# A change to a kernel

A Trainium2 kernel in Tile. Each change is traced through the code before it is run; then its result is given, and at the end why.

## The inputs

From the reference program:

~~~python
D_MODEL = 1024
BATCH = 1
SEQ = 512
DEPTH = 2
HEAD_DIM = 64
N_HEADS_A = 8
N_HEADS_B = 8
N_KV_HEADS_B = 2
DILATED_BRANCHES = ((128, 1), (512, 4), (2048, 16))
WINDOW_B = 128
REL_BUCKETS = 32
REL_MAX_DIST = 1024
N_REL_HEADS = N_HEADS_A + N_HEADS_B
D_ATTN_IN = (3 * N_HEADS_A + N_HEADS_B + 2 * N_KV_HEADS_B) * HEAD_DIM
D_ATTN_OUT = (N_HEADS_A + N_HEADS_B) * HEAD_DIM
RWKV_HEAD = 64
RWKV_HEADS = D_MODEL // RWKV_HEAD
DECAY_LORA = 64
AAA_LORA = 64
GATE_LORA = 128
D_FF = 4 * D_MODEL
N_ATTN_LAYERS = (DEPTH + 1) // 2
N_RWKV_LAYERS = DEPTH // 2
NORM_EPS = 1e-6
GN_EPS = 64e-5
NEG_INF = -1e30
F32 = jnp.float32
DEPTH_2 = 1
PLE_DIM = 256
S5_WIDTH = 512
S5_GROUP = 16
S5_GROUPS = S5_WIDTH // S5_GROUP
S5_STATE = 64
S5_DT_MIN = 1e-3
S5_DT_MAX = 1e-1
LRU_WIDTH = 1280
LRU_HEADS = 10
LRU_HEAD_DIM = LRU_WIDTH // LRU_HEADS
LRU_C = 8.0
CONV_WIDTH = 4
IN_COLS = 2 * S5_WIDTH + 2 * LRU_WIDTH + 2 * D_MODEL
_drawn_inputs = setup_inputs
def setup_inputs(seed=0):
    out = dict(first_inputs(seed))
    for name, value in second_inputs(seed + 1).items():
        if name != "x":
            out[name + "_2"] = value
    return out
def setup_inputs(seed=0):
    import zlib
    import numpy as np
    out = dict(_drawn_inputs(seed))
    spreads = {}
    factors = {'attn_sink': 8.0,
     'rk_gn_b': 4.613,
     'rk_w1': 5.709,
     'rk_w2': 6.013,
     's5_a_re_2': 64.0,
     's5_a_im_2': 37.576,
     's5_log_dt_2': 45.056,
     's5_b_re_2': 52.864,
     's5_b_im_2': 54.632,
     's5_c_re_2': 52.768,
     's5_c_im_2': 51.952,
     'conv_b_2': 5.697,
     'lru_b_a_2': 44.761,
     'lru_b_x_2': 8.0,
     'g_post_2': 2.849}
    for name, (base, spread) in spreads.items():
        noise = np.random.default_rng([zlib.crc32(name.encode()), seed]).standard_normal(out[name].shape)
        drawn = base * np.exp(spread * noise) if base else spread * noise
        out[name] = __import__('jax').numpy.asarray(drawn.astype(out[name].dtype))
    for name, factor in factors.items():
        out[name] = (out[name] * factor).astype(out[name].dtype)
    return out
~~~

## The kernel

This version passes the check below. Parts that the changes do not touch are left out, as marked.

~~~python
import math
from contextlib import ExitStack
import numpy as np
import concourse.bass as bass
import concourse.tile as tile
from concourse import mybir
from concourse._compat import with_exitstack
from concourse.masks import make_identity
F32 = mybir.dt.float32
F32R = mybir.dt.float32r
AF = mybir.ActivationFunctionType
ALU = mybir.AluOpType
AX = mybir.AxisListType
PSUM = bass.MemoryType.PSUM
S = 512
D = 1024
NT = 4
KD = 8
class Net:
# ... lines 20 to 29 left out
    def weave(self, streams, slow=1.0):
        nc = self.nc
        seen = len(nc.cur_bb.bb.instructions)
        free, ready, last, used, cols, table = {}, {}, {}, [128], {}, [AF.Exp]
# ... lines 34 to 96 left out
        engine = lambda x: "PE" if callable(x[3]) else x[3] if isinstance(x[3], str) else x[3][0]
# ... lines 98 to 110 left out
    def pool(self, ctx, name, bufs=1, **k):
        return ctx.enter_context(self.tc.tile_pool(name=name, bufs=bufs, reuse_waits="tile", **k))
# ... lines 113 to 144 left out
    def rstd(self, x, n=D, eps=1e-6):
        nc = self.nc
        sq = self.nrm.tile([128, n], mybir.dt.bfloat16, name="sq", tag="sq", bufs=1)
        ss = self.nrm.tile([128, 1], F32, name="ss", tag="ss")
# ... lines 149 to 159 left out
        for half in range(2):
# ... lines 161 to 171 left out
        def tile(i):
            u = self.nrm.tile([128, D], F32, name="u", tag="u")
            r = self.rstd(h[i])
            self.nc.vector.scalar_tensor_tensor(out=u, in0=h[i], scalar=r, in1=gb, op0=ALU.mult, op1=ALU.mult)
            self.transpose_split(u, i, hi, lo)
# ... lines 177 to 276 left out
    def attention(self, h, g_pre, w_in, sink, w_out, rel_table, onehot, biasc, scratch, g_post):
# ... lines 278 to 280 left out
        with ExitStack() as c:
# ... lines 282 to 309 left out
            qs, ks, vs, tts, acc, oT, held = {}, {}, {}, {}, {}, {}, dict(w=0, mm=0, s=0, pt=0, close=0)
# ... lines 311 to 342 left out
                    t = tts[c, e] = sp.tile([128, 896], F32, name="tt", tag="tt", bufs=3)
                    nc.sync.dma_start(out=t[:, :n], in_=bass.AP(scratch.tensor, (2 * c + e) * 1024 + 384 - lo, [[1, 128], [1, n]]))
            def heads_q(c, p):
                t = at.tile([128, 2, S], F32R, name="qs", tag="qs", bufs=3)
                half = [slice(0, 64), slice(64, 128)]
# ... lines 348 to 356 left out
            def heads_k(p):
                t = at.tile([128, 2, 2, S], F32R, name="ks", tag="ks", bufs=3)
                half = [slice(0, 64), slice(64, 128)]
# ... lines 360 to 457 left out
            def unit(s):
                for m in range(s, 32, UNITS):
# ... lines 460 to 479 left out
                    for e in range(2):
                        yield DV, ps[e], tts[c, e]
                        if e == 0:
                            pr2 = (self.nrm.tile([128, D], F32, name="u", tag="u") if s else
                                   sp.tile([128, D], F32, name="pr", tag="pr", bufs=1))
                        pr = pr2[:, e * 512:(e + 1) * 512]
                        V.tensor_tensor_reduce(out=pr[:, :n], in0=ps[e][:, :n], in1=tts[c, e][:, o:o + n], scale=-1.0,
# ... lines 487 to 491 left out
                    for e in range(2):
                        yield AC, prs[e]
                        A.activation(out=prs[e][:, :n], in_=prs[e][:, :n], func=AF.Exp, scale=-1.0, bias=mn[:, i, e:e + 1],
# ... lines 495 to 518 left out
            def close():
                for c in range(8):
                    yield lambda: done[c] == 4
                    mn, den, pv = acc[c]
                    if c > 3:
                        es = small.tile([128, NT, 2], F32, name="es", tag="es", bufs=2)
                        yield DV, mn
                        V.tensor_tensor(out=es, in0=mn, in1=sk[:, 2 * c - 8:2 * c - 6].unsqueeze(1).to_broadcast([128, NT, 2]),
# ... lines 527 to 536 left out
                    V.tensor_copy(out=rb, in_=den.unsqueeze(3).to_broadcast([128, NT, 2, 64]))
# ... lines 538 to 550 left out
                    t = oT[c] = at.tile([128, 2, S], F32R, name=f"oT{c}", tag="qs", bufs=3) if c == 7 else \
                        sp.tile([128, 2, S], F32R, name=f"oT{c}", tag="va" if c > 4 else f"oT{c}", bufs=2 if c > 4 else 1)
# ... lines 553 to 556 left out
            outs = [at.tile([128, 2, D], F32, name="ao", tag="ks", bufs=3) for _ in range(2)]
# ... lines 558 to 594 left out
    def sincos_small(self, pool, th, n, tag):
# ... lines 596 to 621 left out
        sn, cs = t("sn"), t("cs")
        v.scalar_tensor_tensor(out=sn, in0=s, scalar=2.0, in1=c, op0=ALU.mult, op1=ALU.mult)
        v.scalar_tensor_tensor(out=cs, in0=s, scalar=-2.0, in1=s, op0=ALU.mult, op1=ALU.mult)
        v.tensor_scalar(out=cs, in0=cs, scalar1=1.0, scalar2=None, op0=ALU.add)
        return cs, sn
# ... lines 627 to 647 left out
    def s5_prep(self, keep, a_re, a_im, log_dt, b_re, b_im, c_re, c_im, s5_d, conv_w, conv_b, b_a, b_x, lam, ks_d, es_d, cs_d):
        nc, tc = self.nc, self.tc
        V, G = nc.vector, nc.gpsimd
        TT = lambda e, o, a, b, op: e.tensor_tensor(out=o, in0=a, in1=b, op=op)
        STT = lambda e, o, a, s, b, o0, o1: e.scalar_tensor_tensor(out=o, in0=a, scalar=s, in1=b, op0=o0, op1=o1)
        TS = lambda e, o, a, s1, s2, o0, o1: e.tensor_scalar(out=o, in0=a, scalar1=s1, scalar2=s2, op0=o0, op1=o1)
        M, AD, SU = ALU.mult, ALU.add, ALU.subtract
        k = {}
        with tc.tile_pool(name="s5e", bufs=1) as s5e:
# ... lines 657 to 696 left out
            V.tensor_copy(out=raw3[:, 2, :].rearrange("p (b n) -> p b n", b=2), in_=ld.unsqueeze(2).to_broadcast([16, 2, 64]))
# ... lines 698 to 701 left out
            for j, t in enumerate((lre, lim, ldt)):
# ... lines 703 to 709 left out
            cs, sn = self.sincos_small(s5e, th, 16, "q")
# ... lines 711 to 713 left out
            TT(V, pwr[:, :, 1], rho, cs, M)
            TT(V, pwi[:, :, 1], rho, sn, M)
# ... lines 716 to 737 left out
            pr = [(cs, sn)]
# ... lines 739 to 747 left out
            for j in range(4):
# ... lines 749 to 752 left out
                for lv in range(6):
                    m = 1 << lv
                    wr, wi = (t[:, ps4].unsqueeze(2).to_broadcast([128, 4, m]) for t in (pr[3 + lv][0], nwi[lv]))
                    self.cmul(G, s5e, er[:, :, m:2 * m], ei[:, :, m:2 * m], er[:, :, 0:m], ei[:, :, 0:m], wr, wi, [4, m], "et")
                for n, t in enumerate((er, ei)):
# ... lines 758 to 765 left out
            self.cmul(V, s5e, bbr, bbi, bb[0], bb[1], zr.unsqueeze(2).to_broadcast([128, 16, 16]),
                      zi.unsqueeze(2).to_broadcast([128, 16, 16]), [16, 16], "cm", tags=("tA", "tB"))
# ... lines 768 to 779 left out
            for j in range(4):
                for hp in range(2):
                    pr_ = slice(4 * j + 2 * hp, 4 * j + 2 * hp + 2)
                    b = lambda t, ax, m: t.unsqueeze(ax).to_broadcast([128, 2, m, 16])
# ... lines 784 to 789 left out
                    for n, t in enumerate((wr, wi)):
# ... lines 791 to 795 left out
                        nc.sync.dma_start(out=cs_d[j, :, n, 0, 256 * hp:256 * hp + 256], in_=wT)
                        nc.sync.dma_start(out=cs_d[j, :, n, 1, 288 * hp:288 * hp + 288], in_=t.rearrange("p a b c -> p (a b c)"))
                    for hf in range(2):
                        kp = self.pt.tile([16, 2, 128], F32, name="ptr", tag="ptr")
                        for g in range(2):
                            for n, (b_, w_) in enumerate(((bbr, wr), (bbi, wi))):
                                r0 = slice(64 * hf, 64 * hf + 64)
                                nc.tensor.matmul(kp[:, g, :], lhsT=b_[r0, 4 * j + 2 * hp + g, :],
                                                 rhs=w_[r0, g, 0:8].rearrange("p a b -> p (a b)"), start=(n == 0), stop=(n == 1))
                        V.tensor_copy(out=kt[:, :, 128:256], in_=kp)
                        nc.sync.dma_start(out=ks_d[8 * j + 4 * hp:8 * j + 4 * hp + 4].rearrange("(a b) c x -> b c a x", b=2)[hf], in_=kt)
        return k
    def block2(self, h_src, kp, p, g_pre, w_in, w_glu, w_bs, w_a, w_x, w_bl, w_out, g_post, w_ple, w_gate,
               us_d, ks_d, ys_d, es_d, cs_d, h, before, out):
        nc, tc = self.nc, self.tc
        V, G, A = nc.vector, nc.gpsimd, nc.scalar
        TT = lambda e, o, a, b, op: e.tensor_tensor(out=o, in0=a, in1=b, op=op)
# ... lines 813 to 815 left out
        M, AD, SU = ALU.mult, ALU.add, ALU.subtract
        PE, AC, DV, PO = "PE", "Activation", "DVE", "Pool"
# ... lines 818 to 832 left out
        with ExitStack() as c0:
            yp = self.pool(c0, "yp")
            col, hb, nsp4 = kp["col"], kp["hb"], kp["nsp4"]
            half = lambda nm, t=F32: yp.tile([128, S], t, name=nm, tag=nm)
            xs = [half(f"ys0{j}") for j in range(4)]
            yl, ys = {}, {}
            sl = [yp.tile([128, S], F32, name=f"sl{k}") for k in range(4)]
            with ExitStack() as c2:
# ... lines 841 to 864 left out
                def project():
                    ps = [self.bank() for _ in range(4)]
                    halves = [self.products(ps[j], wt[j], u, 2) for j in range(4)]
                    for j, x in enumerate(halves + halves):
                        yield PE, *wt[j % 4], *u
                        next(x)
                    for n, (kind, k) in enumerate(order):
                        if n < 4:
                            pm = ps[n]
                            yield AC, pm
                        else:
                            yield lambda: n in wt and (kind != "x" or k < RING or (kind, k - RING) in did)
                            wh, wl = wt[n]
                            pm = self.bank()
                            yield PE, wh, wl, pm
                            for kk in range(KD):
                                self.mm3(pm, (wh[:, kk, :], wl[:, kk, :]), (u[0][:, kk, :], u[1][:, kk, :]), kk == 0, kk == KD - 1)
                                if kk % 4 == 3:
                                    yield (PE,) if kk == 3 else (AC, pm)
                        cnt["w"] += 1
                        if kind == "s":
                            ACT(xs[k], pm, AF.Copy)
                            yield DV, pm
                            xp = s5.tile([128, 8, 64], F32, name="xp", tag="tC")
                            V.tensor_copy(out=xp, in_=pm.rearrange("p (q t) -> p t q", t=8))
                            nc.sync.dma_start(out=us_d[k * 128:(k + 1) * 128, :], in_=xp.rearrange("p t q -> p (t q)"))
                        elif kind == "x":
                            t = lp.tile([128, 3 + S], F32, name="xt", tag="xt", bufs=RING)
                            G.memset(t[:, 0:3], 0.0)
                            ACT(t[:, 3:], pm, AF.Copy)
                        else:
                            t = sl[k] if kind == "h" else half(f"yl0{k}")
                            ACT(t, pm, AF.Tanh, scale=0.5)
                            yield DV, t
                            STT(V, t, t, 1.0, pm, AD, M)
                        got[kind, k] = None if kind == "s" else t
                def s5_core():
                    f2 = lambda t: t.rearrange("p a q -> p (a q)")
                    nxt = {}
                    def load(nm, j, *sh):
                        if j == 4:
                            return
                        t = nxt[nm] = s5.tile([128] + list(sh), F32, name=nm, tag=nm)
# ... lines 908 to 917 left out
                    for nm, *sh in (WT, EE, TZ, WO):
                        load(nm, 0, *sh)
                    yield lambda: ("s", 3) in got
                    for j in range(4):
# ... lines 922 to 944 left out
                        V.tensor_copy(out=rt, in_=kp["rho8"][:, ps4].unsqueeze(2).to_broadcast([128, 4, 64]))
# ... lines 946 to 996 left out
                        ys[j] = [half(f"ys{n}{j}", F32R) for n in range(2)]
                        ACT(ys[j][0], yj, AF.Copy, scale=0.5)
                        yield DV, ys[j][0]
                        STT(V, ys[j][1], yj, 0.5, ys[j][0].bitcast(F32), M, SU)
                ths = {}
                def lru(s):
                    T = lambda nm, w=S: lp.tile([128, w], F32, name=nm, tag=f"{nm}{s}")
                    for k in range(s, 10, 2):
# ... lines 1005 to 1026 left out
                        th_, ti, w_ = th2[:, s, :], T("ti"), half(f"yl1{k}")
                        ACT(th_, pa, AF.Tanh, scale=0.5, bias=hb[:, k:k + 1])
                        yield AC, th_
                        ACT(w_, th_, AF.Exp, scale=nsp4[:, k:k + 1], bias=nsp4[:, k:k + 1])
                        yield AC, th_
                        ACT(th_, th_, AF.Tanh, scale=nsp4[:, k:k + 1], bias=nsp4[:, k:k + 1])
                        yield AC, px
                        ACT(ti, px, AF.Tanh, scale=0.5, bias=hb[:, 10 + k:11 + k])
# ... lines 1035 to 1041 left out
                        if ("sq", k ^ 1) in did:
                            yield AC, th2
                            ACT(th2, th2, AF.Sqrt, scale=-0.25)
# ... lines 1045 to 1054 left out
                        yl[k] = [half(f"yl{n}{k}", F32R) for n in range(2)]
# ... lines 1056 to 1059 left out
            with ExitStack() as c2:
# ... lines 1061 to 1063 left out
                def mmk(pm, w, src, ks, first, last):
                    for n, k in enumerate(ks):
                        self.mm3(pm, (w[0][:, n, :], w[1][:, n, :]), src[k],
                                 first and n == 0, last and n == len(ks) - 1)
                kc = lambda w, c, n: w[0:n * 128, c * 128:(c + 1) * 128].rearrange("(k p) c -> p k c", p=128)
                for k in range(4):
                    wh, wl = self.chunk(kc(w_glu, 4 + k, 4), kc(w_glu, k, 4))
                    pb = self.bank()
                    mmk(pb, (wh, wl), ys, range(4), True, True)
                    tb = gp.tile([128, S], F32, name="tb", tag="tb")
                    ACT(tb, pb, AF.Tanh, scale=0.5)
                    STT(V, tb, tb, 1.0, sl[k], AD, M)
                    pa = self.bank()
                    mmk(pa, (wh[:, 4:8], wl[:, 4:8]), ys, range(4), True, True)
                    TT(V, tb, pa, tb, M)
                    ACT(yg[k][0], tb, AF.Copy, scale=0.25)
                    STT(V, yg[k][1], tb, 0.25, yg[k][0].bitcast(F32), M, SU)
                for k in range(8):
# ... lines 1082 to 1084 left out
                    for n in range(2):
                        def ev(pm, n=n):
                            t_[n] = gp.tile([128, S], F32, name=f"tg{n}", tag=f"tg{n}")
                            ACT(t_[n], pm, AF.Tanh, scale=0.5)
# ... lines 1089 to 1099 left out
                for k in range(8):
                    ACT(mh[:, k, :], mg[k], AF.Copy, scale=0.5)
                    STT(V, ml[:, k, :], mg[k], 0.5, mh[:, k, :].bitcast(F32), M, SU)
            with ExitStack() as c3:
# ... lines 1104 to 1107 left out
                for ch in range(2):
                    ws = [self.chunk(w_out[j * 256:(j + 1) * 256, ch * 512:(ch + 1) * 512].rearrange("(k p) c -> p k c", p=128))
                          for j in range(4)]
                    for i in range(NT):
                        pm = self.bank()
                        t = slice(i * 128, (i + 1) * 128)
                        for k in range(8):
                            wh, wl = ws[k // 2]
                            self.mm3(pm, (mh[:, k, t], ml[:, k, t]), (wh[:, k % 2, :], wl[:, k % 2, :]), k == 0, k == 7)
                        V.tensor_copy(out=outs[i][:, ch * 512:(ch + 1) * 512], in_=pm)
# ... lines 1118 to 1136 left out
                for ch in range(2):
# ... lines 1138 to 1140 left out
                    for i in range(NT):
                        t = slice(i * 128, (i + 1) * 128)
                        pm = self.bank()
                        for k in range(8):
                            wh, wl = ws[k // 2]
                            self.mm3(pm, (xh[:, k, t], xl[:, k, t]), (wh[:, k % 2, :], wl[:, k % 2, :]), k == 0, k == 7)
# ... lines 1147 to 1150 left out
                        ACT(t_, pm, AF.Tanh, scale=0.5)
# ... lines 1152 to 1159 left out
    def rwkv(self, g_pre, mu_p, mu_n, w_r, w_k, w_v, w_o, k_k, k_a, r_k, gn_w, gn_b, w0, w1, w2, a0, a1, a2,
             g1, g2, g_post, rkv_d, y_d, nd_d, xd_d, masks, h, h_d, before, after):
        nc, tc = self.nc, self.tc
        V, G = nc.vector, nc.gpsimd
        TT = lambda e, o, a, b, op: e.tensor_tensor(out=o, in0=a, in1=b, op=op)
# ... lines 1165 to 1167 left out
        MM = lambda o, l, r, a, b: nc.tensor.matmul(o, lhsT=l, rhs=r, start=a, stop=b)
        M, AD, SU, BY = ALU.mult, ALU.add, ALU.subtract, ALU.bypass
# ... lines 1170 to 1174 left out
        def tile(i):
            nc.sync.dma_start(out=h_d[i * 128:(i + 1) * 128, :], in_=h[i])
            ui = self.nrm.tile([128, D], F32, name="u", tag="u")
            rs = self.rstd(h[i])
            STT(V, ui, h[i], rs, g_in, M, M)
            for half in range(2):
                p = self.pt.tile([128, 4, 128], F32, name="ptr", tag="ptr")
                for q in range(4):
                    k = half * 4 + q
                    nc.tensor.transpose(p[:, q, :], ui[:, k * 128:(k + 1) * 128], self.ident)
                uo = u[:, half * 4:half * 4 + 4, 1 + i * 128:1 + (i + 1) * 128]
                if half:
                    V.tensor_copy(out=uo, in_=p)
                else:
                    ACT(uo, p, AF.Copy)
        yield tile
        with ExitStack() as c0:
            prm = self.pool(c0, "rprm", side="right")
            with ExitStack() as c1:
# ... lines 1194 to 1196 left out
                for n, lst in enumerate(((("mp", mu_p, 48), ("mn", mu_n, 48)),
# ... lines 1198 to 1227 left out
            for hp in range(2):
                hs = slice(64 * hp, 64 * hp + 64)
# ... lines 1230 to 1232 left out
            with ExitStack() as c1:
                mxp, tmp = self.pool(c1, "mxp", 12), self.pool(c1, "mtmp", 3)
                def mix(c):
                    res = []
                    for k in range(KD):
                        m = mxp.tile([128, 2, S], F32R, name="mx", tag="mx")
                        t = tmp.tile([128, S], F32, name="mt", tag="mt")
                        ACT(t, u[:, k, 1:S + 1], AF.Copy, scale=c0v[:, c * 8 + k:c * 8 + k + 1])
# ... lines 1241 to 1251 left out
                def lora1(w, mx, func, dst, scale=1.0, post=False):
                    wt = self.chunk2(w) if w.shape[-1] == 64 else None
                    def ev(p):
                        ACT(dst, p, func, scale=scale)
# ... lines 1256 to 1266 left out
                for j, (w, c, f) in enumerate(((w1, 1, AF.Tanh), (a1, 4, AF.Copy))):
                    t = tmp.tile([128, S], F32, name="lt", tag="lt", bufs=2)
                    th = tmp.tile([128, S], F32R, name="lth", tag="lth", bufs=2)
                    lora1(w, mix(c), f, t)
                    ACT(th, t, AF.Copy)
                    for d in range(2):
                        hs = slice(64 * d, 64 * d + 64)
                        V.tensor_copy(out=lhl[0:64, d, j], in_=th[hs])
                        TT(V, lhl[64:128, d, j], t[hs], th[hs].bitcast(F32), SU)
                big(w_v, 2, mix(3))
                big(w_r, 0, mix(0))
                xg = mix(5)
                for d in range(2):
                    lora1(g1[d], xg, AF.Tanh, lg[d], 0.5, True)
            before.close()
            with ExitStack() as c1:
# ... lines 1283 to 1301 stand in the diff
                TQ = lambda: T2("tmq", 3)[:, :S]
                H = lambda i: slice(64 * i, 64 * i + 64)
                Q = lambda i: slice(32 * i, 32 * i + 32)
                c64 = lambda t: t[:, :S].rearrange("p (c t) -> p c t", t=64)
                c65 = lambda t: t.rearrange("p (c t) -> p c t", t=65)
                flat = lambda t: t.rearrange("p a b -> p (a b)")
                chunk_of = lambda n: (n, 7 - n)
                rows = lambda p: slice(p * 128, (p + 1) * 128)
                PE, AC, DV, PO = "PE", "Activation", "DVE", "Pool"
                sts = [{} for _ in range(8)]
                done = dict(merge=0, lora=0, tail=0, early=0, bk=0, pre=0, inverse=0, mid=0, post=0, step=0)
                done["side", 0] = done["side", 1] = 0
                selr = sh.tile([128, 16], F32, name="selr")
                for p in range(8):
                    TS(V, selr[:, 2 * p:2 * p + 2], sel2, col("rk", p), None, M, BY)
                def head_bcast(r, t):
                    yield AC, r
                    ACT(t.rearrange("p (a b) -> p a b", b=64), r.unsqueeze(2).to_broadcast([128, 8, 64]), AF.Copy)
# ... lines 1320 to 1324 left out
                def front(p, st):
                    yield lambda: done["lora"] >= 4 * p
                    w = ld.tile([128, 2, 2, 128], F32, name="w", tag="w")
                    for e in range(2):
                        nc.sync.dma_start(out=w[H(e), :, 0, :], in_=w2[:, :, rows(p)].rearrange("d l c -> l d c"))
                        nc.sync.dma_start(out=w[H(e), :, 1, :], in_=a2[:, :, rows(p)].rearrange("d l c -> l d c"))
# ... lines 1331 to 1337 left out
                    k, r = (ld.tile([128, S], F32, name=n, tag=n, bufs=1) for n in "kr")
# ... lines 1339 to 1343 left out
                    ACT(kk, k, AF.Copy, scale=col("kk", p))
# ... lines 1345 to 1348 left out
                    for i in range(16):
                        MM(b[Q(i % 4), i // 4 * 2:i // 4 * 2 + 2], t[:, i * 32:i * 32 + 32], sel2, True, True)
                    yield DV, b
                    rn = stp.tile([128, 8], F32, name="rn", tag="rn")
                    TS(V, rn, b[:, 0:8], 1e-24, None, ALU.max, BY)
                    yield PO, rn
                    TT(G, rn, rn, self.mhalf.to_broadcast([128, 8]), ALU.pow)
# ... lines 1356 to 1359 left out
                def half(p, st, d):
                    yield lambda: "w" in st
                    wh, wl = st["w"]
                    l, P, ta, kd = (T2(f"{n}{d}", 1) for n in "lPtk")
                    l3, ta, kd = c65(l)[:, :, 1:65], ta[:, :S], kd[:, :S]
                    def lora(j):
                        b = bank()
                        MM(b, wh[:, d, j], lhl[:, d, j], True, False)
                        MM(b, wl[:, d, j], lhl[:, d, j], False, True)
                        done["lora"] += 1
                        return b
                    def tanh(j, o, b):
                        ACT(o, b, AF.Tanh, scale=0.5, bias=hwa[:, j * 16 + d * 8 + p:j * 16 + d * 8 + p + 1])
# ... lines 1373 to 1375 left out
                    G.memset(c65(l)[:, :, 0:1], 0.0)
                    yield AC, b
                    tanh(0, l3, c64(b))
# ... lines 1379 to 1383 left out
                    tanh(1, ta, b)
                    yield DV, l
                    V.tensor_tensor_scan(out=P, data0=cm, data1=l, initial=0.0, op0=M, op1=AD)
                    yield AC, ta
                    ACT(kd, ta, AF.Identity, scale=hka[:, p:p + 1], bias=omk[:, p:p + 1])
                    yield AC, ta
                    ACT(ta, ta, AF.Identity, scale=self.mhalf, bias=self.mhalf)
                    ez, ex = l, P
                    yield AC, P
                    ACT(ez, P, AF.Exp, scale=-KAP if d else KAP)
                    yield AC, P
                    ACT(ex, P, AF.Exp, scale=KAP if d else -KAP)
                    yield lambda: "kk" in st
                    k, r, kk = st["k"], st["r"], st["kk"]
                    yield PO, kd, k
                    TT(G, kd, kd, k, M)
                    yield PO, ta, kk
                    TT(G, ta, ta, kk, M)
# ... lines 1402 to 1408 stand in the diff
                        bk = st["bk", d, h] = arp.tile([128, 4, 2, 64], F32, name=f"bk{d}{h}", tag=f"bk{d}{h}", bufs=1)
                        c = slice(4 * (h ^ d), 4 * (h ^ d) + 4)
                        be = c65(ex)[:, c, d:d + 64]
                        af = c65(ex)[:, c, 1 - d:65 - d]
                        e3 = c65(ez)[:, c, 1 - d:65 - d]
                        yield PO, kd, ez
                        TT(G, bk[:, :, 1 - d, :], c64(kd)[:, c], e3, M)
                        yield DV, kk, ex
                        TT(V, A[:, c, d, :], c64(kk)[:, c], be, M)
                        yield DV, ta, ez
                        TT(V, bk[:, :, d, :], c64(ta)[:, c], e3, M)
                        yield PO, ex, r
# ... lines 1421 to 1428 stand in the diff
                    yield PE, kd
                    b = bank()
                    for i in range(16):
                        MM(b[Q(i % 4), i // 4 * 2:i // 4 * 2 + 2], kd[:, i * 32:i * 32 + 32], selr[:, 2 * p:2 * p + 2], True, True)
                    yield DV, b
                    V.tensor_copy(out=st["bns"][:, d], in_=b[:, 0:8])
                    st["bonus", d] = True
                def scores(p, st):
                    nt_ = T2("nt", 1)[:, :S].rearrange("p (a b) -> p a b", b=32)
                    for i in range(4):
                        yield lambda: min(done["side", 0], done["side", 1]) > 2 * p + i // 2 and done["step"] >= 2 * (4 * p + i - 9) + 2
                        bk, ar = ([st[x] for x in y] for y in ((("bk", 0, i // 2), ("bk", 1, i // 2)), (("ar", 0), ("ar", 1))))
                        bks = lambda d, c: flat(bk[d][:, c % 4])
                        at = qp.tile([128, 2, 2, 3, 128], F32, name="at", tag="at")
                        for hp in range(2):
                            yield PE, *bk, *ar
                            b = bank().rearrange("p (j x) -> p j x", j=2)
                            for j in range(2):
                                for d in range(2):
                                    c = chunk_of(2 * i + j)[d]
                                    MM(b[:, j, 128 * d:128 * d + 128], bks(d, c)[H(hp)], flat(ar[d][H(hp), c]), True, True)
                            yield DV, b
                            TT(V, at[:, :, hp, 0::2, :], b.rearrange("p j (d x) -> p j d x", d=2), mk.unsqueeze(1).to_broadcast([128, 2, 2, 128]), M)
# ... lines 1452 to 1464 left out
                        for j in range(2):
                            for d in range(2):
                                nc.tensor.transpose(b[:, j, d, :], bks(d, chunk_of(2 * i + j)[d]), self.ident)
# ... lines 1468 to 1472 left out
                def inverse(p, st):
                    yield lambda: done["pre"] > p
                    N = sh.tile([128, 32, 32], F32, name="N", tag="N")
                    X = sh.tile([128, 16, 32], F32, name="X", tag="X")
                    for e in range(2):
                        nc.sync.dma_start(out=N[H(e)].rearrange("p a b -> p (a b)"), in_=nd_d[p])
                        nc.sync.dma_start(out=X[H(e)], in_=nd_d[p].rearrange("x (i e t) -> x i e t", e=2, t=32)[:, :, e, :])
                    yield DV, N, X
                    xt = sh.tile([128, 240], F32, name="xt_", tag="xt_")
                    for j in range(1, 31):
                        m, n = (j + 1) // 2, 31 - j
                        t = xt[:, :m * n].rearrange("p (i c) -> p i c", c=n)
                        TT(V, t, X[:, 0:m, j].unsqueeze(2).to_broadcast([128, m, n]),
                           N[:, j, j + 1:32].unsqueeze(1).to_broadcast([128, m, n]), M)
# ... lines 1487 to 1489 left out
                    for e in range(2):
                        V.memset(flat(X[H(e)])[:, e:512:34], 1.0)
                        nc.sync.dma_start(out=xd_d[p].rearrange("x (i e t) -> x i e t", e=2, t=32)[:, :, e, :], in_=X[H(e)])
                    done["inverse"] += 1
                def early(p, st):
# ... lines 1495 to 1498 left out
                    uv = [uvp.tile([128, 8, 2, 64], F32, name=f"uv{d}", tag=f"uv{d}") for d in range(2)]
                    st["uv"] = uv
                    for d in range(2):
                        yield PO,
                        G.memset(uv[d][H(d)], 0.0)
                    yield PE, v
                    b = bank().rearrange("p (c t) -> p c t", t=128)
                    for c in range(4):
                        MM(b[:, c, :], v[:, 128 * c:128 * c + 128], cmat, True, True)
                    for e in range(2):
                        yield AC, b
                        ACT(uv[0][64:128].rearrange("p (c e) h v -> p c e (h v)", e=2)[:, :, e], b[H(e)], AF.Copy)
                    nc.sync.dma_start(out=uv[1][0:64], in_=uv[0][64:128])
                    done["early"] += 1
                def merge(p, st):
                    yield lambda: done["inverse"] > p and done["early"] > p
                    yz = sh.tile([128, 32, 32], F32, name="yz", tag="yz")
                    yb, zb = yz[:, 0:16], yz[:, 16:32]
                    t3 = tts[p % 2].rearrange("p c h t -> p (c h) t")
# ... lines 1518 to 1523 left out
                    V.transpose(out=zb, in_=yb)
                    for q in range(2):
                        nc.sync.dma_start(out=t3[Q(2 + q), :, 32 * q:32 + 32 * q], in_=zb[Q(2 + q)])
                    for q in range(2):
                        yield AC, yz
                        ACT(yb[Q(2 * q)], zb[Q(2 * q)], AF.Copy)
                    mx, rsb = yb, zb
                    b = bank().rearrange("p (x t) -> p x t", t=32)
                    for i in range(4):
                        if i % 2 == 0:
                            yield PE, st["at", i], mx
                        for x in range(4 * i, 4 * i + 4):
                            for d in range(2):
                                o = 32 + 32 * d
                                MM(b[Q((1, 2)[d] if x % 2 else 3 * d), x, :], st["at", i][Q(3 * d), x // 2 % 2, x % 2, 2 * d, o:o + 32], mx[Q(3 * d), x, :], True, True)
                    for d in range(2):
                        for hp in range(2):
                            yield AC, b
                            ACT(rsb[Q(1 + d), hp::2], b[Q(1 + d if hp else 3 * d), hp::2], AF.Copy)
                    b = bank().rearrange("p (x t) -> p x t", t=32)
                    for x in range(16):
                        if x % 8 == 0:
                            yield PE, rsb, mx
                        for d in range(2):
                            MM(b[Q(1 + d if x % 2 else 3 * d), x, :], rsb[Q(1 + d), x, :], mx[Q(1 + d), x, :], True, True)
                    for d in range(2):
                        for hp in range(2):
                            yield AC, b
                            ACT(t3[Q(3 * d), hp::2, 32 - 32 * d:64 - 32 * d], b[Q(1 + d if hp else 3 * d), hp::2], AF.Copy)
                    st["merged"] = True
                    done["merge"] += 1
                def lhs(at, d, hp):
                    return flat(at[:, hp])[:, 64 + 128 * d:192 + 128 * d]
                def mid(p, st):
                    yield lambda: "merged" in st
                    ar, uv, tt = [st["ar", d] for d in range(2)], st["uv"], tts[p % 2]
                    def ahead(i):
                        b = bank().rearrange("p (j h e x) -> p j h e x", j=2, h=2, e=2)
                        at = st["q", i]
                        for j in range(2):
                            cs = chunk_of(2 * i + j)
                            for d in range(2):
                                MM(b[H(d), j, :, 0, :], ar[d][:, cs[d], d, :], self.ident.rearrange("p (h x) -> p h x", h=2), True, True)
                            for hp in range(2):
                                for d in range(2):
                                    MM(b[H(d), j, hp, 1, :], at[:, j, hp, 2 * d, H(d)], uv[d][:, cs[d], hp, :], True, True)
                        return b
                    for i in range(4):
                        yield lambda: ("q", min(i + 1, 3)) in st and done["step"] >= 2 * (4 * p + i - 3) + 2
                        at = st["q", i]
                        if i == 0:
                            yield PE, at, *uv
# ... lines 1576 to 1579 left out
                        if i < 3:
                            yield PE, st["q", i + 1]
                            nx = ahead(i + 1)
                        yield PE, ax, tt
                        b = bank().rearrange("p (j h x) -> p j h x", j=2, h=2)
                        for j in range(2):
                            for hp in range(2):
                                for d in range(2):
                                    MM(b[H(d), j, hp, :], tt[H(d), 2 * i + j, hp, :], ax[H(d), 2 * j + hp], True, True)
                        yield AC, b
                        ta = tas[i % 2]
                        for d in range(2):
                            ACT(ta[H(d), d], b[H(d), :, :, 0:64], AF.Copy)
                        yield AC, b
                        ACT(uv[0][H(0), 2 * i:2 * i + 2], b[H(0), :, :, 64:128], AF.Copy)
                        yield AC, b
                        ACT(uv[1][H(1), 6 - 2 * i:8 - 2 * i][:, ::-1], b[H(1), :, :, 64:128], AF.Copy)
                        yield PE, ta
                        b = bank().rearrange("p (j d x) -> p j d x", j=2, d=2)
                        for j in range(2):
                            for d in range(2):
                                for hp in range(2):
                                    MM(b[H(hp), j, d, :], ta[:, d, j, hp, :], lhs(at[:, j], d, hp), True, True)
                        yield DV, b
                        m = mp.tile([128, 2, 2, 128], F32, name="m", tag="m", bufs=3)
                        for d in range(2):
                            cs = slice(6 - 2 * i, 8 - 2 * i) if d else slice(2 * i, 2 * i + 2)
                            r = ar[d][:, cs, 1 - d, :]
                            TT(V, m[:, :, d, H(d)], b[:, :, d, H(d)], r[:, ::-1] if d else r, AD)
                        i4 = lambda t: t.rearrange("p j d x -> p j (d x)")[:, :, 64:192].rearrange("p j (d x) -> p j d x", d=2)
                        TT(V, i4(m), i4(b), ident2.unsqueeze(1).unsqueeze(1).to_broadcast([128, 2, 2, 64]), AD)
                        st["m", i] = m
                        b = nx
                    done["mid"] += 1
                def chain(p, st):
# ... lines 1615 to 1651 stand in the diff
                    w = ld.tile([128, 2, 128], F32, name="wg", tag="wg")
                    v = ld.tile([128, S], F32, name="v", tag="vg")
                    nc.sync.dma_start(out=v, in_=rkv_d[2, rows(p), :])
                    for d in range(2):
                        nc.sync.dma_start(out=w[:, d, :], in_=g2[d][:, rows(p)])
                    ys = []
                    for d in range(2):
                        y = TQ()
                        b = yield from head_bcast(st["bns"][:, d], y)
                        yield DV, b
                        TT(V, y, b, v, M)
                        ys.append(y)
# ... lines 1664 to 1666 left out
                    rn = stp.tile([128, 16], F32, name="rg", tag="rg")
# ... lines 1668 to 1672 left out
                        V.tensor_reduce(out=rn[:, 8 * hf:8 * hf + 8], in_=sq, axis=AX.X, op=AD)
                    yield DV, rn
                    TS(V, rn, rn, 1.0 / 64, 64e-5, M, AD)
                    yield PO, rn
                    TT(G, rn, rn, self.mhalf.to_broadcast([128, 16]), ALU.pow)
                    for half in range(2):
                        yield PO, rn
                        TT(G, o3[:, 8 * half:8 * half + 8], o3[:, 8 * half:8 * half + 8], rn[:, 8 * half:8 * half + 8].unsqueeze(2).to_broadcast([128, 8, 64]), M)
                        yield PE, o
                        b = bank().rearrange("p (c t) -> p c t", t=128)
                        for q in range(4):
# ... lines 1684 to 1690 stand in the diff
                        yield PE, w
                        b = bank()
                        MM(b, w[:, d, :], lg[d], True, True)
                        yield DV, b, ys[d]
                        STT(V, ys[d], ys[d], col("gb", p), b, AD, M)
                    yield PO, ys[0], ys[1]
                    TT(G, ys[0], ys[0], ys[1], AD)
                    nc.sync.dma_start(out=y_d[rows(p), :], in_=ys[0])
                def each(f):
                    for p in range(8):
                        yield from f(p, sts[p])
                self.weave([(each(f), 0.0) for f in (
                    chain, mid, inverse, early, merge, scores, front, lambda p, st: half(p, st, 0), lambda p, st: half(p, st, 1), post)])
            h = after()
            with ExitStack() as c1:
# ... lines 1706 to 1715 left out
                for ch in range(2):
                    ws = [self.chunk(w_o[j * 256:(j + 1) * 256, ch * 512:(ch + 1) * 512].rearrange("(k p) c -> p k c", p=128))
                          for j in range(4)]
                    for i in range(NT):
                        pm = self.bank()
                        t = slice(i * 128, (i + 1) * 128)
                        for k in range(8):
                            wh, wl = ws[k // 2]
                            self.mm3(pm, (yh[:, k, t], yl[:, k, t]), (wh[:, k % 2, :], wl[:, k % 2, :]), k == 0, k == 7)
                        V.tensor_copy(out=outs[i][:, ch * 512:(ch + 1) * 512], in_=pm)
# ... lines 1726 to 1767 left out
def kernel_body(ctx: ExitStack, tc: tile.TileContext, a: dict, out: bass.AP):
# ... lines 1769 to 1775 left out
    def open_pools(c, inner, *mm):
# ... lines 1777 to 1779 left out
        hp = n.pool(inner, "hp")
        n.open_nrm(inner)
        return [hp.tile([128, D], F32, name=f"h{i}") for i in range(NT)]
# ... lines 1783 to 1793 left out
    before, inner, kept = ExitStack(), ExitStack(), {}
# ... lines 1795 to 1815 left out
    ks, es, cs = dram("ks_s", (32, 16, 256)), dram("es_s", (256, 1024)), dram("cs_s", (4, 128, 2, 2, 576))
    def second(h):
        kept["h"] = h
        return mlp(1, h, lambda: kept.update(n.s5_prep(
            kept["pool"], b('s5_a_re'), b('s5_a_im'), b('s5_log_dt'), b('s5_b_re'), b('s5_b_im'), b('s5_c_re'), b('s5_c_im'),
            w('s5_d'), b('conv_w'), w('conv_b'), w('lru_b_a'), w('lru_b_x'), w('lru_lambda'), ks, es, cs)))
    part = then(part, second)
    part = then(part, lambda _: n.block2(
        h3, kept, a['p_2'][0, 0], w('g_pre'), b('w_in'), b('w_glu'), b('w_bs'), b('lru_w_a'), b('lru_w_x'), b('w_bl'),
        b('w_out'), w('g_post'), b('w_ple'), b('w_ple_gate'), dram("us_s", (512, 512)), ks, dram("ys_s", (512, 512)), es, cs,
# ... lines 1826 to 1844 left out
~~~

## The check

Each version is built for the chip and then run in the instruction-level simulator with its race detector on. The run must end, and the outputs must be finite and agree with the reference within bounds. A version can fail by a data race, a semaphore race, a deadlock, NaN or inf, wrong values, a read of memory that it has not written, or a refusal by the build. The simulator fills memory that was never written with NaN and refuses most reads of bytes that still belong to an earlier tile. Tile gives a tile its slot at its first write; tiles of one tag take their slots in the order in which the code first writes them, while other ready work may be reordered; a deadlock over slots is found when the kernel is built. The race detector takes semaphore waits and drains, with what follows from them, as order. Queue order serves between TensorE's matmuls and transposes, except in the row-tile case below; on another engine it does not order a compute instruction's write after an earlier compute instruction's read, whatever the distance. It also counts as data races, when nothing orders them, two engines on one PSUM bank and 32-partition quadrant, reads included; two matmuls from different row tiles of one tiling mode into one bank and quadrant; and two Pool instructions in which different Q7 cores both read or both write the same 16 partitions, the cores being counted from each operand's start partition. A wait on an engine's compute instruction covers its earlier compute instructions. Most reads of SBUF or PSUM bytes last written under another tensor's name are refused, padding included.

## Change 1, to the kernel above

~~~diff
--- before.py
+++ after.py
@@ -1283,19 +1283,18 @@
                 P1 = lambda nm, bufs, **k: self.pool(c1, nm, bufs, **k)
                 sh, stp, ld, tp = P1("sh", 1), P1("stp", 2), P1("ld", 1), P1("tp", 2)
                 arp, uvp, qp, mp = P1("arp", 3), P1("uvp", 2), P1("qp", 9), P1("mp", 2)
-                pm, pu = P1("pm", 5, space=PSUM), P1("pu", 3, space=PSUM)
+                pm, pu = P1("pm", 5, space=PSUM), P1("pu", 1, space=PSUM)
                 mk = sh.tile([128, 2, 128], F32, name="mk")
                 nc.sync.dma_start(out=mk, in_=masks.rearrange("d p t -> p d t"))
                 cm = sh.tile([128, 520], mybir.dt.bfloat16, name="cm")
                 V.memset(cm, 1.0)
                 V.memset(cm.rearrange("p (c t) -> p c t", t=65)[:, :, 0:1], 0.0)
-                zb = sh.tile([128, 128], mybir.dt.bfloat16, name="zb")
-                V.memset(zb, 0.0)
                 ident2 = sh.tile([128, 64], F32, name="ident2")
                 TT(V, ident2, self.ident[:, 0:64], self.ident[:, 64:128], AD)
                 zeros = lambda nm, shape: [sh.tile([128] + shape, F32, name=f"{nm}{j}") for j in range(2)]
-                tts, ss, tas = zeros("tt", [8, 2, 64]), zeros("ss", [2, 128]), zeros("ta", [2, 2, 2, 64])
-                for j, t in enumerate(tts + ss + tas):
+                tts, tas = zeros("tt", [8, 2, 64]), zeros("ta", [2, 2, 2, 64])
+                ss = [sh.tile([128, 2, 64], F32, name=f"ss{j}") for j in range(2)]
+                for j, t in enumerate(tts + tas):
                     (V, G)[j % 2].memset(t, 0.0)
                 bank = lambda: pm.tile([128, 512], F32, name="mb", tag="mb")
                 T2 = lambda tag, bufs=2: tp.tile([128, 520], F32, name="tmp", tag=tag, bufs=bufs)
@@ -1402,7 +1401,7 @@
                     yield lambda: done["step"] >= 8 * (p - 3 + 1) and done["post"] >= p - 3
                     A = st["ar", d] = arp.tile([128, 8, 2, 64], F32, name=f"ar{d}", tag=f"ar{d}")
                     if "wc" not in st:
-                        st["wc"] = stp.tile([128, 2, 8], F32, name="wc", tag="wc", bufs=3)
+                        st["wc"] = stp.tile([128, 7, 2], F32, name="wc", tag="wc", bufs=3)
                         st["bns"] = stp.tile([128, 2, 8], F32, name="bns", tag="bns", bufs=4)
                     for h in range(2):
                         yield lambda: done["bk"] >= 2 * p + h - 1
@@ -1421,8 +1420,8 @@
                         TT(G, A[:, c, 1 - d, :], c64(r)[:, c], af, M)
                         done["side", d] += 1
                     yield DV, ex
-                    for hp in range(2):
-                        V.tensor_copy(out=st["wc"][H(1 - d), hp], in_=c65(ez if d else ex)[H(hp), :, 64])
+                    w = st["wc"][:, :, d]
+                    V.tensor_copy(out=w[:, ::-1] if d else w, in_=c65(ez if d else ex)[:, 0:7, 64])
                     yield PO, kd
                     TT(G, kd, r, kd, M)
                     done["tail"] += 1
@@ -1615,37 +1614,37 @@
                     yield lambda: done["post"] > p - 1
                     o = uvp.tile([128, 8, 2, 64], F32, name="o", tag="o", bufs=1)
                     st["o"] = o
-                    def free(n):
-                        cp = pu.tile([128, 2, 128], F32, name="cp", tag="cp")
-                        if n:
-                            MM(cp, zb, zb.unsqueeze(1).to_broadcast([128, 2, 128]), True, False)
+                    def states(n):
+                        t = pu.tile([128, 2, 64], F32, name="cs", tag="cs", bufs=2)
                         for d in range(2):
                             for hp in range(2):
-                                for e in range(2):
-                                    MM(cp[H(e), d, H(hp)], lhs(st["q", n // 2][:, n % 2], d, hp)[:, H(e)], st["uv"][d][:, chunk_of(n)[d], hp, :], n == 0, n == 0)
-                        return cp
+                                MM(t[H(hp), d, :], lhs(st["q", n // 2][:, n % 2], d, hp)[:, H(1 - d)], st["uv"][d][:, chunk_of(n)[d], hp, :], d == 0, n == 0 and d == 1)
+                        return t
                     for n in range(8):
                         if n % 2 == 0:
                             yield lambda: ("m", n // 2) in st
                             yield PE, *st["uv"], st["q", n // 2]
-                            cp = free(n)
-                        s, sn = ss[n % 2], ss[(n + 1) % 2]
-                        yield PE, st["m", n // 2], s
-                        if n:
-                            for d in range(2):
-                                MM(cp[:, d, :], st["m", n // 2][:, n % 2, d, :], s[:, d, :], False, d == 1)
-                        nx = free(n + 1) if n % 2 == 0 else None
-                        yield DV, cp
+                            cs = states(n)
+                        s, sn, m = ss[n % 2], ss[(n + 1) % 2], st["m", n // 2]
                         if n < 7:
-                            for d in range(2):
-                                for hp in range(2):
-                                    i, o_ = cp[H(1 - d), d, H(hp)], sn[H(hp), d, H(hp)]
-                                    w = st["wc"][H(1 - d), hp, (6 - n if d else n):(7 - n if d else n + 1)]
-                                    ACT(o_, i, AF.Copy, scale=w)
+                            if n:
+                                yield PE, m, s
+                                for d in range(2):
+                                    for hp in range(2):
+                                        MM(cs[H(hp), d, :], m[H(hp), n % 2, d, H(1 - d)], s[H(hp), d, :], False, d == 1)
+                            yield DV, cs
+                            TT(V, sn, cs, st["wc"][:, n, :].unsqueeze(2).to_broadcast([128, 2, 64]), M)
+                        yield PE, m, s
+                        cp = pu.tile([128, 2, 64], F32, name="cp", tag="cp")
+                        for d in range(2):
+                            for hp in range(2):
+                                MM(cp[H(d), hp, :], lhs(st["q", n // 2][:, n % 2], d, hp)[:, H(d)], st["uv"][d][:, chunk_of(n)[d], hp, :], True, n == 0)
+                                if n:
+                                    MM(cp[H(d), hp, :], m[H(hp), n % 2, d, H(d)], s[H(hp), d, :], False, True)
+                        if n % 2 == 0:
+                            cs = states(n + 1) if n < 6 else None
                         yield AC, cp
-                        for d in range(2):
-                            ACT(o[H(d), chunk_of(n)[d]].rearrange("p h v -> p (h v)"), cp[H(d), d, :], AF.Copy)
-                        cp = nx
+                        ACT(o[:, n], cp, AF.Copy)
                         done["step"] += 1
                 def post(p, st):
                     yield lambda: done["step"] >= 8 * p and ("bonus", 0) in st and ("bonus", 1) in st
@@ -1684,7 +1683,7 @@
                             nc.tensor.transpose(b[:, q, :], o[:, half * 4 + q].rearrange("p h v -> p (h v)"), self.ident)
                         for d in range(2):
                             yield DV, b
-                            y3 = c64(ys[d])[:, half * 4:half * 4 + 4]
+                            y3 = c64(ys[d])[:, 4 - half * 4:8 - half * 4][:, ::-1] if d else c64(ys[d])[:, half * 4:half * 4 + 4]
                             STT(V, y3, b[:, :, H(d)], col("gw", p), y3, M, AD)
                     done["post"] += 1
                     for d in range(2):
~~~

### Trace

1. The hunks, in order.
- Pools: `pu` goes from 3 to 1 buffer; `zb` goes; `ss` becomes two `[128, 2, 64]` tiles with no memset.
- `wc` changes from `[128, 2, 8]` to `[128, 7, 2]`.
- `half`: one copy over all 128 partitions writes `wc[:, :, d]`, reversed for d=1.
- `chain`: `cp` splits into `cs` (tag `cs`, bufs=2) and `cp` (tag `cp`, one buffer); one VectorE multiply writes `sn`; `o[:, n]` takes `cp` whole.
- `post`: `y3` is chunk-reversed for d=1.

2. PSUM space. `pm` has 5 banks, `cs` 2, `cp` 1, each tile padded to a bank: 8, equal to the earlier 5+3. It fits.

3. Is `ss` read before it is written? At n=0 every read of `s` sits under `if n:`. `TT(V, sn, cs, ...)` at n=0 writes all of `ss[1]`, which n=1 reads. n=1 writes `ss[0]`, n=2 reads it. n=6 writes `ss[1]`, n=7 reads it. The memset is not needed.

4. `wc`. The old scale was column `6 - n` for d=1 and `n` for d=0. With `w[:, ::-1]`, `wc[:, n, 1]` holds chunk 6-n of `ez`, and `wc[:, n, 0]` holds chunk n of `ex`. The source partitions `H(hp)` now match `cs[H(hp), d, :]`. Reads occur for n=0..6 only, within the 7 entries. Both d columns are written, one per `half` stream. The operands of the multiply are one PSUM input and one SBUF input, which is legal on VectorE.

5. Slots of `cs`. n=0 takes slot 0 with `states(0)`, then slot 1 with `states(1)`. n=1 reads slot 1. n=2 takes slot 0 (last read at n=0) and slot 1 (last read at n=1). At n=6, `states(6)` is built, then `cs = None`. n=7 skips the `n < 7` block and never touches `cs`. Each reader precedes the next first write, so no cycle forms. The single `cp` slot waits on the previous `ACT(o[:, n], cp, ...)`, which depends only on earlier work.

6. Accumulation flags in `cs`. The Trainium skill, "PSUM — Partial Sum Buffer", states that a start flag clears the written-bits of the whole bank on the quadrants written, and that a matmul without it overwrites where the bit is clear and adds where it is set. In `states`, order is (d,hp) = (0,0), (0,1), (1,0), (1,1). (0,0) starts quadrants 0-1 and writes columns 0-63; (0,1) starts quadrants 2-3. The d=1 matmuls have no start, find columns 64-127 clear and overwrite. The later `MM(cs[H(hp), d, :], m[...], s[...], False, d == 1)` finds all bits set and adds. The sums are right. How the builder treats a `start=False` first write is not in the printed lines.

7. Row tiles in `cs`. `m[H(hp), ...]` and `s[H(hp), d, :]` start at partition 0 for hp=0 and 64 for hp=1, so these are 64-row matmuls on two row tiles. Their outputs are `cs[H(hp), ...]`: row tile 0 writes quadrants 0-1, row tile 64 writes quadrants 2-3. Two row tiles never meet in one quadrant. The `states` matmuls into the same quadrants contract over all 128 partitions, a different tiling mode, so the rule on row tiles of one mode does not reach them.

8. Flags in `cp`. For d=0: start into columns 0-63, add, then start into columns 64-127 (clearing the bits of columns 0-63, whose group is finished), add. The data of hp=0 survives the clear. The values are right.

9. Row tiles in `cp`. The new line is `MM(cp[H(d), hp, :], m[H(hp), n % 2, d, H(d)], s[H(hp), d, :], False, True)`. At n=1, d=0 the issue order is:
- A0: 128 rows, out partitions 0-63, columns 0-63.
- B0: rows 0-63, out partitions 0-63, columns 0-63.
- A1: 128 rows, out partitions 0-63, columns 64-127.
- B1: rows 64-127, out partitions 0-63, columns 64-127.

`cp` is 128 fp32 columns, 512 bytes per partition, inside one bank. B0 and B1 are both 64×64 matmuls of one tiling mode, from row tiles 0 and 64, and both write quadrants 0-1 of that bank. For d=1 the same pair writes quadrants 2-3. The removed code had one `MM(cp[:, d, :], st["m", n // 2][:, n % 2, d, :], s[:, d, :], ...)` over 128 rows, with no row tiling.

10. Does anything order B0 before B1? The check counts two matmuls from different row tiles of one mode into one bank and quadrant as a data race, and queue order does not serve across row tiles. The same skill page warns that the ISA cannot restrict this and that software must synchronise; disjoint columns do not help. Tile gives two TensorE instructions queue order only. A wait would help only if B1 or A1 waited on something following B0. All four read `st["q"]`, `st["uv"]`, `m` and `s`, produced before A0 or B0. `s` comes from the multiply of trip n-1, and the `cp` slot wait is taken by A0. No `yield` and no other engine's work on `cp` lies between them. A1 stands between, but it is linked to B0 by queue order, not by a semaphore or drain. The passing `merge` and `mid` loops route their row tiles to distinct quadrants (for example `b[H(d), j, hp, :]` with `tt[H(d), ...]`), so they give no cover. Most of the body of `weave` is left out. On the printed lines the pair is unordered at p=0, n=1, and likewise for n=1..7 of every p.

11. `o` layout. `cp[H(d), hp, :]` matches the old `cp[H(d), d, H(hp)]`. `o[:, n]` now holds chunk n on partitions 0-63 and chunk 7-n on partitions 64-127. In `post`, half=0, d=1: `[:, 4:8][:, ::-1]` gives chunks 7,6,5,4 for n=0..3; half=1 gives 3,2,1,0 for n=4..7. Both equal 7-n. The group-norm lines using `o3` are partly left out; `rn` is indexed alongside `o3`.

12. Engines on PSUM. VectorE reads `cs`, ScalarE reads `cp`, in separate tiles and so separate banks. TensorE's `states(n + 1)` writes the other `cs` slot while `cp` is read. No two-engine collision arises.

13. Weighing. Space, slots, first reads, flags and index maps close. One fault stands: the two 64-row accumulating matmuls into the same quadrants of `cp`, present on every schedule from p=0, n=1. A builder refusal over the flags is possible but unsupported by printed lines. The remaining doubt is whether the detector takes the full-height A1 as ordering. The forecast is a data race on the `cp` bank.

Verdict before the run: it fails with a data race (chance of passing: 30 in 100).

### Result

The version failed with a data race.

~~~text
PsumBankConflict: PSUM bank conflict (core 0): PE WRITE(cp_7495) and the earlier PE WRITE(cp_7495) both use PSUM bank 7, partitions 0-31, and nothing orders them: the earlier instruction is PE instruction #4138 and engine PE is only synchronized with PE instructions through #4120. PSUM collision: two Tensor Engine matmuls from different row tiles (stationary operands at SBUF partitions 0 and 64, tiling mode 64x64) write the same PSUM bank quadrant (partitions 0-63 and 0-63) without ordering. The PE array runs different row tiles of one tiling mode concurrently; on trn2 this is NRT error 1004 (PSUM_COLLISION) at 4 or more fp32 columns per matmul and silently wrong sums at 1-2 columns.
Prior Instruction I-7497 :  PE Matmult out=[dt.float32@cp_7495_set:[[128, 64], [1, 64]]] in=[dt.float32@ss1_6297_set:[[128, 64], [1, 64]], dt.float32@m_7405_set+256:[[512, 64], [1, 64]]] start_tensor_calc=False stop_tensor_calc=True tile_size=(64, 64) tile_position=(0, 0) 
Current Instruction I-7499 :  PE Matmult out=[dt.float32@cp_7495_set+64:[[128, 64], [1, 64]]] in=[dt.float32@ss1_6297_set+8192:[[128, 64], [1, 64]], dt.float32@m_7405_set+33024:[[512, 64], [1, 64]]] start_tensor_calc=False stop_tensor_calc=True tile_size=(64, 64) tile_position=(64, 0) 
~~~

## Trying a fix

Step 9, with step 10 on the missing order, found this fault. The message's I-7497 and I-7499 are B0 and B1: column offsets 0 and 64 of `cp_7495`, tile positions (0, 0) and (64, 0), bank 7, partitions 0-63, with PE synchronized only through #4120 against #4138.

~~~diff
--- before.py
+++ after.py
@@ -1616,5 +1616,5 @@
                     st["o"] = o
                     def states(n):
-                        t = pu.tile([128, 2, 64], F32, name="cs", tag="cs", bufs=2)
+                        t = pu.tile([128, 2, 64], F32, name="cs", tag="cs")
                         for d in range(2):
                             for hp in range(2):
@@ -1636,14 +1636,15 @@
                             TT(V, sn, cs, st["wc"][:, n, :].unsqueeze(2).to_broadcast([128, 2, 64]), M)
                         yield PE, m, s
-                        cp = pu.tile([128, 2, 64], F32, name="cp", tag="cp")
+                        cp = [pu.tile([128, 64], F32, name=f"cp{hp}", tag=f"cp{hp}") for hp in range(2)]
                         for d in range(2):
                             for hp in range(2):
-                                MM(cp[H(d), hp, :], lhs(st["q", n // 2][:, n % 2], d, hp)[:, H(d)], st["uv"][d][:, chunk_of(n)[d], hp, :], True, n == 0)
+                                MM(cp[hp][H(d)], lhs(st["q", n // 2][:, n % 2], d, hp)[:, H(d)], st["uv"][d][:, chunk_of(n)[d], hp, :], True, n == 0)
                                 if n:
-                                    MM(cp[H(d), hp, :], m[H(hp), n % 2, d, H(d)], s[H(hp), d, :], False, True)
+                                    MM(cp[hp][H(d)], m[H(hp), n % 2, d, H(d)], s[H(hp), d, :], False, True)
                         if n % 2 == 0:
                             cs = states(n + 1) if n < 6 else None
-                        yield AC, cp
-                        ACT(o[:, n], cp, AF.Copy)
+                        yield AC, *cp
+                        for hp in range(2):
+                            ACT(o[:, n, hp, :], cp[hp], AF.Copy)
                         done["step"] += 1
                 def post(p, st):
~~~

Each head's outputs get their own bank, so row tiles 0 and 64 no longer meet in `cp`; in `cs` they already use disjoint quadrants. PSUM stays at eight banks: `pm` 5, `cs` 1, `cp0` 1, `cp1` 1. With one `cs` slot, every `states` call follows the multiply that read the previous tile, so no slot cycle forms. The remaining risks are left-out lines of `weave` and of the norm in `post`, and a later fault that the first one hid. Chance of passing: 85 in 100.

The patched version passed the check.

The run confirms the cure: each row tile of the output matmuls has its own bank, and eight banks suffice with one `cs` slot; the patched version was not run on a chip. It gives up the second `cs` slot, so `states(n + 1)` now waits for the multiply that reads the previous `cs`, and one `ACT` into `o` becomes two. The hunks were only tested together. The printed lines show no other place to mend.

## Why change 1 failed

The deciding rule comes from the check: two matmuls from different row tiles of one tiling mode may not write one bank and quadrant unordered, and queue order does not serve there. Before the change, one 128-row matmul per `d` over `cp[:, d, :]` did this work, so no row tiles existed. The Trainium skill, "PSUM — Partial Sum Buffer", reports error 1004 on trn2 for such writes at four or more fp32 columns; these write 64, but with A1 between them, and were not run on a chip.

The trace in hindsight. Steps 9 and 10 decided it, and both hold. The runs settle two doubts: the full-height matmul between the pair (step 13) is not taken as ordering, and the build accepted the `start=False` first writes into `cs` (step 6), which the patched version keeps along with the row-tiled `cs` matmuls of step 7. Step 10 rested on the left-out lines of `weave` adding no wait; the message confirms that none covered the pair. Step 11 rested partly on left-out group-norm lines; the patched version keeps that layout of `o` and passes.

To carry over. When a change splits a 128-row matmul into 64-row ones, list each one's operand start partition, output partitions and bank: different row tiles of one tiling mode writing the same quadrants need different banks, a wait or an explicit drain, since disjoint columns and queue order do not separate them.
